# Forming the Strassen right-hand sums of the gate matmul during the last attention head, with the gate-phase order on ScalarE and VectorE rearranged

A Trainium2 kernel in raw Bass, reviewed for correctness before it was run.

## The reference

~~~python
import jax, jax.numpy as jnp
from jax import lax
import numpy as np
D_MODEL = 1024
BATCH = 1
SEQ = 1024
DEPTH = 1
HEAD_DIM = 64
FOX_HEADS = 8
DIL_GROUPS = ((128, 1), (512, 4), (2048, 16))
DIL_HEADS_PER_GROUP = 4
DIL_HEADS = DIL_HEADS_PER_GROUP * len(DIL_GROUPS)
D_FF = 4 * D_MODEL
ROPE_THETA = 500000.0
ROPE_DIM = HEAD_DIM // 4
Q_BLOCK = 128
EPS = 1e-6
NEG_INF = -1e30
FOX_W = FOX_HEADS * HEAD_DIM
DIL_W = DIL_HEADS * HEAD_DIM
DIL_OUT_W = DIL_HEADS_PER_GROUP * HEAD_DIM
IN_SPLIT_SIZES = (FOX_W, FOX_W, FOX_W, FOX_HEADS, DIL_W, DIL_W, DIL_W, D_MODEL, D_MODEL)
D_IN = sum(IN_SPLIT_SIZES)
kernel_name = 'hybrid_fox_dilated_gated_block'
def _rms_norm(x, g):
    xf = x.astype(jnp.float32)
    y = xf * lax.rsqrt(jnp.mean(xf * xf, axis=-1, keepdims=True) + EPS)
    return (y * g.astype(jnp.float32)).astype(x.dtype)
def _partial_rope(x, positions):
    half = ROPE_DIM // 2
    inv_freq = jnp.power(jnp.float32(ROPE_THETA), -jnp.arange(half, dtype=jnp.float32) * 2.0 / ROPE_DIM)
    ang = positions.astype(jnp.float32)[:, None] * inv_freq[None, :]
    cos = jnp.cos(ang)[None, :, None, :]
    sin = jnp.sin(ang)[None, :, None, :]
    xf = x.astype(jnp.float32)
    x1 = xf[..., :half]
    x2 = xf[..., half:ROPE_DIM]
    out = jnp.concatenate([x1 * cos - x2 * sin, x2 * cos + x1 * sin, xf[..., ROPE_DIM:]], axis=-1)
    return out.astype(x.dtype)
def _fox_attention(q, k, v, log_f):
    B, S, H, D = q.shape
    nb = S // Q_BLOCK
    scale = D ** -0.5
    F = jnp.cumsum(log_f, axis=1)
    F_k = jnp.transpose(F, (0, 2, 1))[:, :, None, :]
    k_pos = jnp.arange(S)
    q_blocks = jnp.swapaxes(q.reshape(B, nb, Q_BLOCK, H, D), 0, 1)
    F_blocks = jnp.swapaxes(F.reshape(B, nb, Q_BLOCK, H), 0, 1)
    def one_block(args):
        q_blk, F_blk, i = args
        s = jnp.einsum('bqhd,bkhd->bhqk', q_blk, k, preferred_element_type=jnp.float32) * scale
        s = s + jnp.transpose(F_blk, (0, 2, 1))[..., None] - F_k
        q_pos = i * Q_BLOCK + jnp.arange(Q_BLOCK)
        mask = k_pos[None, :] <= q_pos[:, None]
        s = jnp.where(mask[None, None], s, NEG_INF)
        p = jax.nn.softmax(s, axis=-1)
        return jnp.einsum('bhqk,bkhd->bqhd', p.astype(v.dtype), v)
    out = lax.map(one_block, (q_blocks, F_blocks, jnp.arange(nb)))
    return jnp.swapaxes(out, 0, 1).reshape(B, S, H, D)
def _dilated_group(q, k, v, window, dilation):
    B, S, H, D = q.shape
    L = S // dilation
    W = window // dilation
    blk = W
    Lp = -(-L // blk) * blk
    nb = Lp // blk
    N = B * dilation
    scale = D ** -0.5
    def to_sub(t):
        t = jnp.transpose(t.reshape(B, L, dilation, H, D), (0, 2, 1, 3, 4)).reshape(N, L, H, D)
        t = jnp.pad(t, ((0, 0), (0, Lp - L), (0, 0), (0, 0)))
        return t.reshape(N, nb, blk, H, D)
    def with_prev(t):
        prev = jnp.pad(t[:, :-1], ((0, 0), (1, 0), (0, 0), (0, 0), (0, 0)))
        return jnp.concatenate([prev, t], axis=2)
    qs = to_sub(q)
    k2 = with_prev(to_sub(k))
    v2 = with_prev(to_sub(v))
    s = jnp.einsum('nbqhd,nbkhd->nbhqk', qs, k2, preferred_element_type=jnp.float32) * scale
    a = jnp.arange(blk)
    kk = jnp.arange(2 * blk)
    bidx = jnp.arange(nb)
    diff = blk + a[:, None] - kk[None, :]
    key_idx = bidx[:, None] * blk - blk + kk[None, :]
    mask = ((diff >= 0) & (diff <= W))[None, :, :] & (key_idx >= 0)[:, None, :]
    s = jnp.where(mask[None, :, None], s, NEG_INF)
    m = jnp.max(s, axis=-1, keepdims=True)
    p = jnp.exp(s - m)
    denom = jnp.sum(p, axis=-1, keepdims=True)
    lse = (m + jnp.log(denom))[..., 0]
    out = jnp.einsum('nbhqk,nbkhd->nbqhd', (p / denom).astype(v.dtype), v2)
    out = out.reshape(N, Lp, H, D)[:, :L]
    out = jnp.transpose(out.reshape(B, dilation, L, H, D), (0, 2, 1, 3, 4)).reshape(B, S, H, D)
    lse = jnp.transpose(lse, (0, 1, 3, 2)).reshape(N, Lp, H)[:, :L]
    lse = jnp.transpose(lse.reshape(B, dilation, L, H), (0, 2, 1, 3)).reshape(B, S, H)
    return out, lse
def _dilated_mixture(q, k, v):
    outs, lses = [], []
    for g, (window, dilation) in enumerate(DIL_GROUPS):
        sl = slice(g * DIL_HEADS_PER_GROUP, (g + 1) * DIL_HEADS_PER_GROUP)
        o, lse = _dilated_group(q[:, :, sl], k[:, :, sl], v[:, :, sl], window, dilation)
        outs.append(o)
        lses.append(lse)
    outs = jnp.stack(outs, axis=0)
    alpha = jax.nn.softmax(jnp.stack(lses, axis=0), axis=0)
    return jnp.sum(alpha[..., None].astype(outs.dtype) * outs, axis=0)
def setup_inputs(seed: int = 0) -> dict:
    key = jax.random.key(seed)
    ks = jax.random.split(key, 12)
    f32 = jnp.float32
    def nrm(k, shape, fan_in):
        return jax.random.normal(k, shape, f32) * (fan_in ** -0.5)
    return {
        'x': jax.random.normal(ks[0], (BATCH, SEQ, D_MODEL), f32),
        'norm_attn_g': 1.0 + 0.02 * jax.random.normal(ks[1], (DEPTH, D_MODEL), f32),
        'w_in': nrm(ks[2], (DEPTH, D_MODEL, D_IN), D_MODEL),
        'b_forget': 2.0 + 0.5 * jax.random.normal(ks[3], (DEPTH, FOX_HEADS), f32),
        'w_branch_a': nrm(ks[4], (DEPTH, FOX_W, D_MODEL), FOX_W),
        'w_branch_b': nrm(ks[5], (DEPTH, DIL_OUT_W, D_MODEL), DIL_OUT_W),
        'w_out': nrm(ks[6], (DEPTH, D_MODEL, D_MODEL), D_MODEL),
        'norm_mlp_g': 1.0 + 0.02 * jax.random.normal(ks[7], (DEPTH, D_MODEL), f32),
        'w_up': nrm(ks[8], (DEPTH, D_MODEL, D_FF), D_MODEL),
        'w_down': nrm(ks[9], (DEPTH, D_FF, D_MODEL), D_FF),
        'norm_final_g': 1.0 + 0.02 * jax.random.normal(ks[10], (D_MODEL,), f32),
    }
def reference(x, norm_attn_g, w_in, b_forget, w_branch_a, w_branch_b, w_out,
              norm_mlp_g, w_up, w_down, norm_final_g):
    B, S, _ = x.shape
    positions = jnp.arange(S)
    split_points = [int(v) for v in np.cumsum(IN_SPLIT_SIZES)[:-1]]
    for l in range(DEPTH):
        h = _rms_norm(x, norm_attn_g[l])
        proj = h @ w_in[l]
        qa, ka, va, fa, qb, kb, vb, ga, gb = jnp.split(proj, split_points, axis=-1)
        log_f = jax.nn.log_sigmoid(fa.astype(jnp.float32) + b_forget[l].astype(jnp.float32))
        oa = _fox_attention(qa.reshape(B, S, FOX_HEADS, HEAD_DIM),
                            ka.reshape(B, S, FOX_HEADS, HEAD_DIM),
                            va.reshape(B, S, FOX_HEADS, HEAD_DIM), log_f)
        qb = _partial_rope(qb.reshape(B, S, DIL_HEADS, HEAD_DIM), positions)
        kb = _partial_rope(kb.reshape(B, S, DIL_HEADS, HEAD_DIM), positions)
        ob = _dilated_mixture(qb, kb, vb.reshape(B, S, DIL_HEADS, HEAD_DIM))
        ya = oa.reshape(B, S, FOX_W) @ w_branch_a[l]
        yb = ob.reshape(B, S, DIL_OUT_W) @ w_branch_b[l]
        mixed = jax.nn.sigmoid(ga) * ya + jax.nn.sigmoid(gb) * yb
        x = x + mixed @ w_out[l]
        h = _rms_norm(x, norm_mlp_g[l])
        x = x + jnp.square(jax.nn.relu(h @ w_up[l])) @ w_down[l]
    return _rms_norm(x, norm_final_g)
_drawn_inputs = setup_inputs
def setup_inputs(seed=0):
    import zlib
    import numpy as np
    out = dict(_drawn_inputs(seed))
    spreads = {}
    factors = {'norm_attn_g': 6.822, 'norm_mlp_g': 8.932, 'norm_final_g': 8.483}
    for name, (base, spread) in spreads.items():
        noise = np.random.default_rng([zlib.crc32(name.encode()), seed]).standard_normal(out[name].shape)
        drawn = base * np.exp(spread * noise) if base else spread * noise
        out[name] = __import__('jax').numpy.asarray(drawn.astype(out[name].dtype))
    for name, factor in factors.items():
        out[name] = (out[name] * factor).astype(out[name].dtype)
    return out
~~~

## The kernel before

This version passed the check below.

Parts that the change does not touch are left out, as marked.

~~~python
from contextlib import ExitStack
import concourse.bass as bass
from concourse import mybir
ALU = mybir.AluOpType
ACT = mybir.ActivationFunctionType
BF16 = mybir.dt.bfloat16
F32 = mybir.dt.float32
F32R = mybir.dt.float32r
AX_X = mybir.AxisListType.X
P = 128
D = 1024
S = 1024
KC = D // P
HD = 64
HALF = 512
EPS = 1e-6
BIG = 1e30
FOX_HEADS = 8
FOX_W = FOX_HEADS * HD
DILATIONS = (1, 4, 16)
DIL_W = 4 * HD * len(DILATIONS)
COL_FA = 3 * FOX_W
COL_QB = COL_FA + FOX_HEADS
COL_KB = COL_QB + DIL_W
COL_VB = COL_KB + DIL_W
COL_GA = COL_VB + DIL_W
COL_GB = COL_GA + D
QSCALE = float(HD) ** -0.5
FMAX = 3.0e38
FF_BLOCKS = 8
N_DIL = 2 * len(DILATIONS)
N_FOX = FOX_HEADS // 2
N_GATE = KC
CH0 = 1
CH_BR = CH0 + 3 * (N_DIL + N_FOX) + 4
CH_OUT = CH_BR + N_GATE
STEPS = 16
BLOCKS = STEPS // 2
MIX = N_DIL + N_FOX
UP = 16
OUT_ORDER = (0, 4, 1, 5, 2, 6, 3, 7)
NB = UP + 32
# ... lines 43 to 56 left out
NG = 6
# ... lines 58 to 60 left out
    if n == NG:
        return [(n - 1, P7), (n - 2, P3), (n - 1, P4), (n - 1, P3)]
    order = [(n, P1), (n - 1, P7), (n - 2, P3), (n, P6), (n - 1, P4), (n, P2), (n, P5)]
    return [x for x in order if x[0] >= 0]
G_PRODUCT = {x: i + 1 for i, x in enumerate(x for n in range(NG + 1) for x in gate_products(n))}
G_FORMS = [(0, 0), (0, 1), (0, 2), (1, 0), (1, 1)]
for _n in range(1, NG):
    G_FORMS += [x for x in ((_n + 1, 0), (_n, 2), (_n + 1, 1)) if x[0] < NG]
G_FORM = {x: i + 1 for i, x in enumerate(G_FORMS)}
def gate_sigmoids(n):
    if n == 0:
        return [(0, "11")]
    if n == NG:
        return [(n - 2, "12"), (n - 1, "22"), (n - 1, "21"), (n - 1, "12")]
    return [x for x in ((n - 1, "22"), (n - 2, "12"), (n - 1, "21"), (n, "11")) if x[0] >= 0]
G_SIG = {x: 4 + i + 1 for i, x in enumerate(x for n in range(NG + 1) for x in gate_sigmoids(n))}
G_SLOT = {"11": (0, 0), "21": (1, 1), "22": (2, 2), "12": (3, 4)}
GATE_STORES = (6, 6, 6, 3, 3, 1, 1, 2)
T_ORDER = ("t2", "t1", "t3", "t4")
T_FORM = {x: i + 1 for i, x in enumerate(T_ORDER)}
T_OPS = 8
N_HALF = 3 * (6 + 4) + 2
def gate_slot(q, what):
    return G_SLOT[what][q % 2]
def form_of(n):
    return n if n < UP else UP + (n - UP) // 2
N_FORM = form_of(NB - 1) + 1
def last_use(u, j):
    return PRODUCT[u if u < UP else 2 * u - UP + 1, j]
PRODUCT = {x: len(G_PRODUCT) + i + 1 for i, x in enumerate(x for n in range(NB + 1) for x in block_products(n))}
A_FORMS = [(0, 0), (0, 1), (0, 2), (1, 0), (1, 1)]
for _n in range(1, UP):
    A_FORMS += [(_n + 1, 0), (_n, 2), (_n + 1, 1)]
A_FORMS += [(UP, 2)] + [(u, b) for u in range(UP + 1, N_FORM) for b in range(3)]
A_FORM = {x: len(G_FORM) + i + 1 for i, x in enumerate(A_FORMS)}
H_FORMS = [(w, k) for k in range(3) for w in ("b11", "b21", "t2")]
H_FORMS += [("b11", 3), ("t13", 0), ("t13", 1), ("t13", 2), ("b21", 3), ("t2", 3), ("t13", 3), ("t4b", 0), ("t4b", 1),
            ("t4b", 2), ("t4b", 3)]
H_FORM = {x: len(T_FORM) + i + 1 for i, x in enumerate(H_FORMS)}
Y_ORDER = (4, 5, 6, 7, 0, 1, 2, 3)
Y_POOL = (2, 5)
D_ORDER = (P1, P6, P2, P5, P7, P4, P3)
D_FORM = {(c, j): 7 * c + i + 1 for c in range(8) for i, j in enumerate(D_ORDER)}
FINAL = [x for n in range(NB - 4, NB + 1) for x in ((n - 1, "22"), (n - 1, "12"), (n - 1, "21"), (n, "11"))
# ... lines 105 to 107 left out
def dn_forms(n):
    early = {UP + 2: [(1, P6)], UP + 3: [(1, P2), (1, P5)], UP + 4: [(1, P7), (1, P4), (1, P3)]}
    if n in early:
        return early[n]
    c, pos = divmod(n - UP, 4)
    c += 1 if pos else 0
    if c < 2 or c > 7:
        return []
    return [(c, j) for j in ((P3,), (P1, P6, P2), (P5,), (P7, P4))[pos]]
def group_steps(t):
# ... lines 118 to 120 left out
    groups = {N_DIL: ((u, 3), (u, 4), (u, 5), (u + 1, 0), (u + 1, 1)),
              N_DIL + 1: ((u, 2), (u, 3), (u, 4), (u, 5), (u + 1, 0)),
              N_DIL + 2: ((u, 1), (u, 2), (u, 3), (u, 4), (u, 5)),
              N_DIL + 3: ((u, 0), (u, 1), (u, 2), (u, 3))}[t]
    steps = (((0, 1, 2, 3), (4, 5, 6, 7), (8, 9, 10, 11), (12, 13, 14, 15)) if t == MIX - 1
             else ((0, 1, 2), (3, 4, 5), (6, 7, 8), (9, 10, 11), (12, 13, 14, 15)))
    return [(u, g, x) for (u, g), x in zip(groups, steps)]
def groups_ended(G):
    t, s = divmod(G - 1, STEPS)
    return [(u, g) for u, g, steps in group_steps(t) if s == steps[-1]]
WIDE_ORDER = ((2, 0), (0, 0), (2, 1), (0, 1), (1, 0), (1, 1))
SUM_ORDER = ((0, 0), (0, 1), (1, 0), (1, 1))
WEIGH_STEPS = {(N_DIL, 2): 0, (N_DIL, 3): 1, (N_DIL, 8): 2, (N_DIL, 9): 3, (N_DIL + 1, 5): 4, (N_DIL + 1, 8): 5}
SUM_STEPS = {(N_DIL, 3): 0, (N_DIL, 10): 1, (N_DIL + 1, 6): 2, (N_DIL + 1, 13): 3}
SECOND_BANK = {N_DIL: (N_DIL + 1, 4), N_DIL + 1: (N_DIL + 2, 3), N_DIL + 2: (N_DIL + 3, 2), N_DIL + 3: (N_DIL + 4, 0)}
HI_STEPS = {(N_DIL, 5): 24, (N_DIL, 11): 25, (N_DIL + 1, 2): 26, (N_DIL + 1, 8): 27, (N_DIL + 1, 13): 28,
            (N_DIL + 2, 4): 29, (N_DIL + 2, 10): 30, (N_DIL + 3, 2): 31, (N_DIL + 3, 9): 32}
LO_STEPS = {(N_DIL, 6): (24, 0), (N_DIL, 7): (24, 1), (N_DIL, 13): (25, 0), (N_DIL, 14): (25, 1),
# ... lines 139 to 141 left out
K_HI_STEPS = {N_DIL: (3, 4), N_DIL + 1: (6, 10), N_DIL + 2: (6, 8)}
K_LO_STEPS = {N_DIL: (4, 5), N_DIL + 1: (11, 12), N_DIL + 2: (9, 10)}
ROTATE_OPS = {3: (0,), 4: (1,), 5: (2, 3), 6: (4, 5), 7: (6, 7), 9: (8,), 10: (9,), 11: (10, 11),
# ... lines 145 to 151 left out
def block_keys(B):
    t, b = divmod(B, BLOCKS)
    keys = [[j for j, _ in key_tiles(t, b // 2 * 2 + e)] for e in range(2)]
    both = [j for j in keys[0] if j in keys[1]]
# ... lines 156 to 191 left out
def build(nc, x, g_attn, w_in, b_forget, w_branch, w_out, g_mlp, w_up, w_down, g_final, rope, f_rows, r_rows, m_rows, a_rows, x_mid, hidden, sg, out):
# ... lines 193 to 199 left out
    with ExitStack() as ctx:
        def sb(name, shape, dt):
            return ctx.enter_context(nc.sbuf_tensor(name, shape, dt))
        def sem(name):
            return ctx.enter_context(nc.semaphore(name))
# ... lines 205 to 218 left out
        up_t13 = [at(f"up_t13_{k}", [P, 2, 2, HALF], F32R, 8 * k) for k in range(4)]
        up_t4b = at("up_t4b", [P, 2, 2, 4, HALF], F32R, 32)
        HI_KB = ((184, 192, 200), (154, 158, 162))
        LO_KB = ((188, 196, 206), (144, 180, 148))
        a_hi_t = [[at(f"a_hi{s}_{b}", [P, 2 + b // 2, HALF], F32R, HI_KB[s][b]) for b in range(3)] for s in range(2)]
        a_lo_t = [[at(f"a_lo{s}_{b}", [P, 2 + b // 2, HALF], F32R, LO_KB[s][b]) for b in range(3)] for s in range(2)]
        a_raw_t = [[at(f"a_raw{s}_{b}", [P, 2 + b // 2, HALF], F32, LO_KB[s][b]) for b in range(3)] for s in range(2)]
        spare = [at(f"spare{i}", [P, 3, HALF], F32, 168 + 6 * i) for i in range(2)]
        FORM_KB = (64, 80, 96, 0, 16, 32, 48)
        dn_b = [at(f"dn_b{j}", [P, 2, 2, 2, HALF], F32R, FORM_KB[j]) for j in range(7)]
        dn_raw = [at(f"dn_raw{j}", [P, 2, 2, 2, HALF], F32, FORM_KB[j]) for j in range(7)]
        f_sq = at("f_sq", [P, 4, HALF], F32, FORM_KB[P1])
        f_acc = at("f_acc", [P, 1024], F32, FORM_KB[P6])
        f_g = at("f_g", [P, 1024], F32, FORM_KB[P6] + 4)
        y_tile = [at(f"y{i}", [P, 1024], F32, FORM_KB[(P2, P5, P7, P4)[i // 2]] + 4 * (i % 2))[:] for i in range(8)]
        gt_b = [at(f"gt_b{j}", [P, 2, 4, HALF], F32R, 64 + 16 * j) for j in range(3)]
        gt_raw = [at(f"gt_raw{j}", [P, 2, 4, HALF], F32, 64 + 16 * j) for j in range(3)]
        t1_raw = at("t1_raw", [P, 4, HALF], F32, 128)
        stage4 = at("stage4", [P, 4, HALF], F32, 128)
        stage5 = sb("stage5", [P, HALF], F32)
        inv_last = at("inv_last", [P, 1024], F32, 206)
        gate_old = at("gate_old", [P, 1024], F32, 180)
        raw_b = [at(f"raw_b{i}", [P, 768], F32, 168 + 3 * i) for i in range(2)]
        wsp_b = [at(f"wsp_b{i}", [P, 2, 768], F32R, 184 + 6 * i) for i in range(2)]
        sgl = [at(f"sgl{i}", [P, 2, 1024], F32, 196 + 8 * i) for i in range(2)]
        ident = sb("ident", [P, P], F32)
        ident_b = sb("ident_b", [P, P], BF16)
        diag_b = sb("diag_b", [P, P], BF16)
        dil_bias = sb("dil_bias", [P, 3, P], F32)
        mean_w = sb("mean_w", [P, P], F32)
        st_rows = sb("st_rows", [P, len(DILATIONS) * P], F32)
        o_part = sb("o_part", [P, 2 * P], F32)
        inv_rows = sb("inv_rows", [P, P], F32)
        dil_stat = sb("dil_stat", [P, len(DILATIONS) * 64], F32)
        fox_stat = sb("fox_stat", [P, 2, STEPS * N_FOX], F32)
        rowinv = sb("rowinv", [P, STEPS * N_FOX], F32)
        xstat = sb("xstat", [P, KC], F32)
        xrstd = sb("xrstd", [P, KC], F32)
# ... lines 257 to 261 left out
        PS = [ctx.enter_context(nc.psum_tensor(f"ps{i}", [P, 1024], F32)) for i in range(4)]
# ... lines 263 to 286 left out
        def evacuated(u, g):
            if u <= N_DIL:
                return 6 * u + g - (1 if g else 0)
            second = (*SECOND_BANK.values(), (N_DIL + 1, 1))
            ends = (u, g) in second or divmod(6 * u + g - 1, 6) in second
            return 6 * u + g - (1 if ends else 0)
        pso = PS[3][:, 0:HALF]
# ... lines 294 to 304 left out
        def score_bias(G, n):
            t, s = divmod(G, STEPS)
            if t >= N_DIL:
                return fbias[t % 2][:, head_of(s), 0:n * P]
# ... lines 309 to 324 left out
        def stat(G, w):
            t, s = divmod(G, STEPS)
            if t >= N_DIL:
                c = (t - N_DIL) * STEPS + head_of(s) * 8 + query_tile(s)
# ... lines 329 to 363 left out
        forget = [x_tile(i)[0:FOX_HEADS] for i in range(4, 8)]
        left, right = slice(0, HALF), slice(HALF, 2 * HALF)
        def ps_bank(i):
            return PS[i // 2][:, (i % 2) * HALF:(i % 2 + 1) * HALF]
# ... lines 368 to 535 left out
        def _(sp):
            def load_chunk(slot, src, dst=None):
                dst = raw[slot][:, :] if dst is None else dst[:, :]
                n = src.shape[1] * src.shape[2]
                sp.dma_start(dst[:, 0:n].rearrange("p (k c) -> p k c", k=src.shape[1]), src).then_inc(w_in_s[slot], 16)
            def load_bias(f):
                for h in range(2):
                    sp.dma_start(fbias[f % 2][:, h, :],
                                 f_rows[2 * f + h:2 * f + h + 1, :].broadcast_to((P, S))).then_inc(fbias_in[f % 2], 16)
            def spread_inverses(f):
# ... lines 546 to 548 left out
                sp.wait_ge(inv_stored, 16 * (f + 1))
                sp.wait_ge(vt_done, 2 * min(N_DIL + f + 2, MIX))
                for h in range(2):
                    sp.dma_start((inv_wide if f < N_FOX - 1 else inv_last[:, :])[h * HD:(h + 1) * HD, :],
# ... lines 553 to 583 left out
            for c in range(2, CH_BR):
# ... lines 585 to 616 left out
                if c == CH0 + 3 * MIX:
                    sp.wait_ge(max_done, STEPS * (MIX - 2))
                    load_bias(3)
                sp.wait_ge(w_lo, c - 1)
# ... lines 621 to 661 left out
            def store_t(q):
                sp.wait_ge(t_ok, 4 * q + 1)
                sp.dma_start(hidden[q, P7], t3).then_inc(t3_out, 16)
                sp.wait_ge(t_ok, 4 * q + 2)
                sp.dma_start(hidden[q, P6], t2).then_inc(t2_out, 16)
                sp.wait_ge(t_ok, 4 * q + 3)
                sp.dma_start(hidden[q, P5], u12).then_inc(t1_out, 16)
                sp.wait_ge(t_ok, 4 * q + 4)
                sp.dma_start(hidden[q, P4], t4).then_inc(t4_out, 16)
            def store_u21(q):
                sp.wait_ge(u21_ok, q + 1)
# ... lines 673 to 696 left out
            def load_sig(m):
# ... lines 698 to 706 left out
                sp.dma_start(sgl[m % 2][:, :, :], sg[m].rearrange("a p c -> p a c")).then_inc(sgl_in[m % 2], 16)
            sp.wait_ge(norm_ok, N_FOX - 1)
            sp.wait_ge(vt_done, 2 * MIX)
            load_ga(0, "a11")
            load_ga(0, "a12")
            store_plain(0, gate0[0])
            sp.wait_ge(tr_done, units_before(STEPS * MIX))
            load_ga(0, "a21")
            load_ga(0, "a22")
# ... lines 716 to 893 left out
        N_CONST = 8 + 2 + 1 + 1 + 2 + 1
        @block.tensor
        def _(pe):
            def products_by_chunk(ps, w, mv, ready, n0):
# ... lines 898 to 904 left out
                return ins
            def split_products(ps, w, mv, ks):
                ins = None
                for half in range(2):
# ... lines 909 to 965 left out
            def scores(G):
# ... lines 967 to 982 left out
                for c0 in range(0, end, 4):
# ... lines 984 to 992 left out
                    for m, (lt, rh, oo) in enumerate(ops):
                        ins = pe.matmul(oo, lt, rh, start=(m == 0), stop=(m == len(ops) - 1), skip_group_check=True)
                ins.then_inc(qk_done, 1)
            def transposes(G):
                pe.wait_ge(exp_done, G + 1)
                if G % STEPS == 3:
                    pe.wait_ge(v_lo, 2 * (G // STEPS) + 2)
                for n, (a, b) in enumerate(units_of(G)):
# ... lines 1001 to 1006 left out
                    ins.then_inc(tr_done, 1)
            def inverse_rows(f):
                pe.wait_ge(inv_done, f + 1)
                pe.wait_ge(on_done, BLOCKS * (N_DIL + f + 1) - (1 if f < N_FOX - 1 else 0))
                pe.transpose(inv_bank, rowinv[:, f * STEPS:(f + 1) * STEPS], ident[:]).then_inc(inv_ok, 1)
            def values(B):
# ... lines 1013 to 1026 left out
            def value_transposes(t, part):
# ... lines 1028 to 1035 left out
                ins.then_inc(vt_done, 1)
            def mixer_steps(first, last, between):
                for G in range(first, last + 2):
                    if G < last:
# ... lines 1040 to 1072 left out
            C = CH0 + 3 * MIX
            def plain_gate(n, half, ks):
                cols = slice(half * HALF, (half + 1) * HALF)
                for k in ks:
# ... lines 1077 to 1080 left out
            def first_gate():
                pe.wait_ge(exp_done, STEPS * MIX)
                pe.wait_ge(w_lo, C + 3)
                plain_gate(0, 0, range(3))
            mixer_steps(STEPS * N_DIL, STEPS * MIX, first_gate)
            for n in range(2):
                if n == 1:
                    pe.wait_ge(w_lo, C + 4)
                for half in range(2):
# ... lines 1090 to 1092 left out
                    elif n == 0:
                        inverse_rows(N_FOX - 1)
            pe.wait_ge(pt_lo, units_before(STEPS * MIX))
            def gate_b(j, part, k):
                if j == P1:
# ... lines 1098 to 1105 left out
            def gate_product(q, j):
                b, i = form_place(j)
                pe.wait_ge(a_lo, G_FORM[q, b])
                if j in (P6, P5, P7, P4):
                    pe.wait_ge(hf_lo, T_FORM[{P6: "t2", P5: "t1", P7: "t3", P4: "t4"}[j]])
                if j == P1:
                    pe.wait_ge(sig_ok, 3 if q < 2 else G_SIG[q - 2, "21"])
# ... lines 1113 to 1216 left out
            def product(n, j):
# ... lines 1218 to 1252 left out
                for k in range(ks):
                    if n == 0:
                        pe.wait_ge(hf_lo, H_FORM[{P1: "b11", P2: "b21", P6: "t2", P5: "t13", P7: "t13", P4: "t4b",
                                                  P3: "t4b"}[j], k])
                    for m, (wp, mp) in enumerate(((0, 0), (0, 1), (1, 0))):
# ... lines 1258 to 1289 left out
        def _(act):
# ... lines 1291 to 1391 left out
            def probs_hi(G):
                for n, (a, b) in enumerate(units_of(G)):
# ... lines 1394 to 1396 left out
                    act.copy(pt_tiles(G, 0, a, b),
                             tr_bank(G, u)[:, 0:(b - a) * P].rearrange("p (j c) -> p j c", c=P)
                             ).then_inc(pt_hi, 1)
            def inverse_rows(f):
                act.wait_ge(inv_ok, f + 1)
                after(act, inv_stored, 16 * f)
# ... lines 1403 to 1408 left out
            def side_work(G):
                t, s = divmod(G, STEPS)
                if t < N_DIL:
                    if s in (2, 7, 13):
# ... lines 1413 to 1417 left out
                if s in K_HI_STEPS.get(t, ()):
                    k_stack(t + 1, K_HI_STEPS[t].index(s))
            def mixer_steps(first, last):
                for G in range(first, last + 3):
                    t, s = divmod(G, STEPS)
                    if first < G <= last:
                        for u, g in groups_ended(G):
                            raw_evacuate(u, g)
                    if G % 2 == 0 and first <= G - 4 < last:
                        if s == 2 and first and G < last:
                            inverse_rows(t - N_DIL - 1)
                        if G == STEPS * N_DIL + 2 and not first:
                            act.wait_ge(stat_t, 1)
                            act.copy(st_rows[0:64, :], PS[0][0:64, 0:3 * P]).then_inc(stat_out, 1)
                        out_part((G - 4) // 2)
                    if first < G <= last and groups_ended(G):
                        side_work(G - 1)
                    if G < last and G // 2 + 1 < BLOCKS * MIX:
                        query_hi(G // 2 + 1, G % 2)
                    if first <= G - 1 < last:
                        probs_hi(G - 1)
                    if G < last:
                        exps(G)
                        if s in (1, 2):
# ... lines 1442 to 1454 left out
            raw_evacuate(0, 5)
            mixer_steps(0, STEPS * N_DIL)
            split_hi(CH0 + 3 * N_DIL + 4)
            raw_evacuate(N_DIL + 1, 0)
# ... lines 1459 to 1463 left out
            act.wait_ge(alpha_f, 2)
            mixer_steps(STEPS * N_DIL, STEPS * MIX)
            act.wait_ge(pv_done, BLOCKS * MIX)
            act.wait_ge(on_done, BLOCKS * MIX)
            def gate_form_hi(q, b):
                if b == 0:
# ... lines 1470 to 1479 left out
                act.copy(a_hi_t[q % 2][b][:], src[:]).then_inc(a_hi, 1)
            def t_hi(what):
                if what == "t1":
                    act.wait_ge(w_used, CH_BR)
                act.wait_ge(h_sum, {"t2": 6, "t1": 4, "t3": 5, "t4": 8}[what])
                if what == "t1":
                    ins = act.copy(hspl[:, 0, 0:4, HALF:2 * HALF], t1_raw[:])
                else:
                    j = ("t2", "t3", "t4").index(what)
                    ins = act.copy(gt_b[j][:, 0, :, :], gt_raw[j][:, 1, :, :])
                ins.then_inc(hf_hi, 1)
# ... lines 1491 to 1495 left out
            def place_free(q, what):
# ... lines 1497 to 1499 left out
                elif gate_slot(q, what) < 4:
                    act.wait_ge(hf_lo, T_FORM["t1"])
            def gate_s2(q):
                act.wait_ge(done, G_PRODUCT[q, P6])
# ... lines 1504 to 1516 left out
                    act.wait_ge(done, G_PRODUCT[q, P4])
                    place_free(q, what)
                    src = bank_a(q)
                else:
                    act.wait_ge(c12_ok if what == "12" else c22_ok, q + 1)
                    src = place
                act.activation(place, src, ACT.Sigmoid).then_inc(sig_ok, 1)
            def branch_hi(k):
                act.wait_ge(done, G_PRODUCT[NG - 1, (P6, P7, P4)[k // 2]])
                if k < 4:
                    act.wait_ge(norm_ok, k + 1)
                src = keep[:, k * 1024:(k + 1) * 1024] if k < 4 else ob[:, (k - 4) * 1024:(k - 3) * 1024]
                act.copy(br_in[:, 0, k, :], src).then_inc(br_hi, 1)
            C = CH0 + 3 * MIX
            act.wait_ge(raw_out, 6 * MIX + 4)
            split_hi(C + 3)
            for x in gate0:
                act.activation(x, x, ACT.Sigmoid).then_inc(sig_ok, 1)
            gate_form_hi(0, 0)
            inverse_rows(N_FOX - 1)
            gate_form_hi(0, 1)
            act.wait_ge(w_used, C + 3)
            act.wait_ge(q_lo, BLOCKS * MIX)
            act.activation(gate_old[:, :], PS[0][:], ACT.Sigmoid).then_inc(sig_ok, 1)
            gate_form_hi(0, 2)
            t_hi("t2")
            act.wait_ge(w_used, C + 4)
            act.wait_ge(x_back[7], 16)
            act.activation(gate_old[:, :], PS[1][:], ACT.Sigmoid).then_inc(sig_ok, 1)
            t_hi("t1")
            gate_s1(0)
            t_hi("t3")
            gate_form_hi(1, 0)
            gate_sigmoid(0, "11")
            gate_s2(0)
            gate_form_hi(1, 1)
            t_hi("t4")
            for n in range(1, NG):
                more = n + 1 < NG
                gate_s1(n)
                if more:
                    gate_form_hi(n + 1, 0)
                gate_s3(n - 1)
                gate_form_hi(n, 2)
                for q, what in gate_sigmoids(n)[:-2]:
                    gate_sigmoid(q, what)
                gate_s2(n)
                gate_sigmoid(n - 1, "21")
                if more:
                    gate_form_hi(n + 1, 1)
# ... lines 1567 to 1603 left out
            def h_hi(what, k):
                if what == "b11":
                    act.wait_ge(h_scaled, 2 * k + 1)
                    ins = act.copy(up_b[0][:, 0, k, :], h_tile(k, 0)[:, left])
                elif what == "b21":
                    act.wait_ge(h_scaled, 2 * k + 2)
                    ins = act.copy(up_b[1][:, 0, k, :], h_tile(k, 1)[:, left])
                elif what == "t2":
                    act.wait_ge(h_sum, T_OPS + 5 * k + 2)
                    ins = act.copy(up_b[2][:, 0, k, :], up_t2[:, 1, k, :])
# ... lines 1614 to 1792 left out
        def _(dve):
# ... lines 1794 to 1866 left out
            def query_lo(B):
                t, b = divmod(B, BLOCKS)
                row = 64 * (b % 2)
                cols = slice(b // 2 * 2 * P, (b // 2 + 1) * 2 * P)
                dve.wait_ge(q_hi, 2 * B + 1)
                dve.scalar_tensor_tensor(out=q_st(B)[row:row + 64, 1, :], in0=q_raw(t)[row:row + 64, cols], scalar=-QSCALE,
# ... lines 1873 to 1880 left out
            def maxes(G):
                n = len(tiles_of(G))
                dve.wait_ge(qk_done, G + 1)
                if G >= STEPS * N_DIL and G % STEPS == 0:
                    f = G // STEPS - N_DIL
# ... lines 1886 to 1896 left out
            def inverses(f):
                dve.wait_ge(exp_done, STEPS * (N_DIL + f + 1))
                cols = slice(f * STEPS, (f + 1) * STEPS)
                dve.reciprocal(rowinv[:, cols], fox_stat[:, 1, cols]).then_inc(inv_done, 1)
            def outs(B):
                t, b = divmod(B, BLOCKS)
                row = 64 * (b % 2)
                dst = dil_out(t // 2, t % 2) if t < N_DIL else keep[:, (t - N_DIL) * 1024:(t - N_DIL + 1) * 1024]
                dve.wait_ge(op_done, B + 1)
                after(dve, comb_ok, t - N_DIL + 1)
                dve.tensor_tensor(pair_tokens(dst[row:row + 64], t, b // 2), pair_view(o_bank(B)[row:row + 64, :], t),
                                  pair_view(o_part[row:row + 64, :], t), ALU.add).then_inc(on_done, 1)
            def weigh(n):
# ... lines 1910 to 1912 left out
            def sum_group(n):
                g, pair = SUM_ORDER[n]
                dst = dil_out(2, pair)
                dve.wait_ge(weighted, WIDE_ORDER.index((g, pair)) + 1)
                after(dve, comb_ok, n - 1)
                dve.tensor_tensor(dst, dst, dil_out(g, pair), ALU.add).then_inc(comb_ok, 1)
            def normalise(f):
                dve.wait_ge(inv_in, 32 * (f + 1))
                dve.wait_ge(on_done, BLOCKS * (N_DIL + f + 1))
                o = keep[:, f * 1024:(f + 1) * 1024]
                dve.tensor_tensor(o, o, inv_wide if f < N_FOX - 1 else inv_last[:, :], ALU.mult).then_inc(norm_ok, 1)
            def side_work(G):
                t, s = divmod(G, STEPS)
                u = t + 1
                jobs = []
                if t == MIX - 1 and s == 10:
                    jobs += [lambda: split_lo(CH0 + 3 * t + 5, 0), lambda: split_lo(CH0 + 3 * t + 5, 1)]
                if t < N_DIL:
# ... lines 1931 to 1943 left out
                return jobs
            def mixer_steps(first, last):
                for G in range(first, last + 3):
                    t, s = divmod(G, STEPS)
                    if G % 2 == 0 and first <= G - 4 < last:
                        outs((G - 4) // 2)
                    jobs = side_work(G) if G < last else []
                    if G < last:
                        maxes(G)
                    for job in jobs[:1]:
                        job()
                    if first <= G - 1 < last:
                        probs_lo(G - 1)
                        if first and G > first and s == 0:
                            inverses(t - N_DIL - 1)
                    if G < last and G % 2 == 0 and G // 2 + 1 < BLOCKS * MIX:
                        query_lo(G // 2 + 1)
                    if s in (1, 2) and G < last:
                        values_lo(t, s - 1)
                    for job in jobs[1:]:
                        job()
                    if G < last and (t, s) in WEIGH_STEPS:
                        weigh(WEIGH_STEPS[t, s])
                    if G < last and (t, s) in SUM_STEPS:
                        sum_group(SUM_STEPS[t, s])
            for n in range(8):
                rotate(0, 0, n // 4, n % 4)
            split_lo(3)
            k_stack(0, 0)
            k_stack(0, 1)
            for n in range(8):
                rotate(0, 1, n // 4, n % 4)
            split_lo(4)
            query_lo(0)
            mixer_steps(0, STEPS * N_DIL)
            split_lo(CH0 + 3 * N_DIL + 4)
            dve.wait_ge(tr_done, units_before(STEPS * N_DIL))
            dve.memset(q_fox[0:64, 1, 1, :].bitcast(F32), 0.0)
            dve.wait_ge(stat_in, 48)
            link(dve.tensor_tensor(by_phase(top, 1), by_phase(group_stat(0, 0).rearrange("p r l -> p (r l)"), 1),
                                   group_stat(1, 0), ALU.min))
            link(dve.tensor_tensor(by_phase(top, 2), by_phase(top, 2), group_stat(2, 0), ALU.min))
            for g in range(3):
                ins = dve.tensor_tensor(by_phase(mix_e[:, g, :], g), by_phase(top, g), group_stat(g, 0), ALU.subtract)
            ins.then_inc(alpha_f, 1)
            dve.wait_ge(lexp_ok, 1)
            for g in range(3):
                ins = dve.tensor_tensor(by_phase(mix_r[:, g, :], g), by_phase(mix_e[:, g, :], g), group_stat(g, 1), ALU.mult)
            link(ins)
            link(dve.tensor_tensor(top, mix_r[:, 0, :], mix_r[:, 1, :], ALU.add))
            link(dve.tensor_tensor(top, top, mix_r[:, 2, :], ALU.add))
            link(dve.reciprocal(top, top))
            for g in range(3):
                ins = dve.tensor_tensor(alpha[:, g, :], mix_e[:, g, :], top, ALU.mult)
            ins.then_inc(alpha_f, 1)
            split_lo(CH0 + 3 * N_DIL + 5)
            mixer_steps(STEPS * N_DIL, STEPS * MIX)
            def add(out, a, b, op=ALU.add):
                return dve.tensor_tensor(out, a, b, op)
            def gate_sums(q):
                a = {x: ga_block(q, x) for x in ("a11", "a12", "a21", "a22", "s1", "s2", "s3", "s4")}
                dve.wait_ge(a_in[q % 2], 64 * (q // 2 + 1))
                if q == 1:
                    dve.wait_ge(x_back[7], 32)
                elif q >= 2:
                    dve.wait_ge(done, G_PRODUCT[q - 2, P5])
                add(a["s1"], a["a21"], a["a22"]).then_inc(a_sum, 1)
                dve.wait_ge(a_sum, 4 * q + 1)
                add(a["s3"], a["a11"], a["a21"], ALU.subtract).then_inc(a_sum, 1)
                add(a["s2"], a["s1"], a["a11"], ALU.subtract).then_inc(a_sum, 1)
                dve.wait_ge(a_sum, 4 * q + 3)
                add(a["s4"], a["a12"], a["s2"], ALU.subtract).then_inc(a_sum, 1)
            def gate_form_lo(q, b):
                dve.wait_ge(a_hi, G_FORM[q, b])
                dve.wait_ge(a_sum, 4 * q + 4)
                src = spare[q % 2] if b == 2 else a_raw_t[q % 2][b]
                add(a_lo_t[q % 2][b][:], src[:], a_hi_t[q % 2][b][:].bitcast(F32), ALU.subtract).then_inc(a_lo, 1)
            l2, l3, l4 = (x[:, 1, :, :] for x in gt_raw)
            z = t1_raw[:, :, :]
            def h_block(e, half):
                return (hspl[:, part, 4 * e:4 * e + 4, half * HALF:(half + 1) * HALF].bitcast(F32) for part in range(2))
            t_steps = [0]
            def t_step(ins):
                t_steps[0] += 1
                ins.then_inc(h_sum, 1)
                dve.wait_ge(h_sum, t_steps[0])
            def t_lo(what):
                dve.wait_ge(hf_hi, T_FORM[what])
                if what == "t1":
                    ins = add(hspl[:, 1, 0:4, HALF:2 * HALF], z, hspl[:, 0, 0:4, HALF:2 * HALF].bitcast(F32), ALU.subtract)
                else:
                    j = ("t2", "t3", "t4").index(what)
                    ins = add(gt_b[j][:, 1, :, :], gt_raw[j][:, 1, :, :], gt_b[j][:, 0, :, :].bitcast(F32), ALU.subtract)
                ins.then_inc(hf_lo, 1)
            def gate_c22(q):
                dve.wait_ge(done, G_PRODUCT[q, P5])
                dve.wait_ge(s3_ok, q + 1)
                o = gate_stage(q, "22")
                add(o, o, bank_c(q)).then_inc(c22_ok, 1)
            def gate_c12(q):
                dve.wait_ge(done, G_PRODUCT[q, P3])
                dve.wait_ge(s2_ok, q + 1)
                o = gate_stage(q, "12")
                add(o, o, bank_c(q)).then_inc(c12_ok, 1)
            def branch_lo(k):
                dve.wait_ge(br_hi, k + 1)
                src = keep[:, k * 1024:(k + 1) * 1024] if k < 4 else ob[:, (k - 4) * 1024:(k - 3) * 1024]
                add(br_in[:, 1, k, :], src, br_in[:, 0, k, :].bitcast(F32), ALU.subtract).then_inc(br_lo, 1)
            C = CH0 + 3 * MIX
            dve.wait_ge(pv_done, BLOCKS * MIX)
            t_step(add(l3, *h_block(0, 1)))
            t_step(add(z, *h_block(0, 0)))
            t_step(add(l2, *h_block(1, 1)))
            split_lo(C + 3)
            t_step(add(z, l3, z, ALU.subtract))
            t_step(add(l3, l2, l3, ALU.subtract))
            t_step(add(l2, l2, z, ALU.subtract))
            gate_sums(0)
            gate_form_lo(0, 0)
            normalise(N_FOX - 1)
            t_step(add(l4, *h_block(1, 0)))
            t_step(add(l4, l4, l2, ALU.subtract))
            gate_form_lo(0, 1)
            t_lo("t2")
            t_lo("t1")
            gate_form_lo(0, 2)
            gate_sums(1)
            gate_form_lo(1, 0)
            t_lo("t3")
            gate_form_lo(1, 1)
            t_lo("t4")
            for n in range(1, NG):
                more = n + 1 < NG
                if more:
                    gate_sums(n + 1)
                gate_c22(n - 1)
                if more:
                    gate_form_lo(n + 1, 0)
                if n >= 2:
                    gate_c12(n - 2)
                gate_form_lo(n, 2)
                if more:
                    gate_form_lo(n + 1, 1)
                else:
                    split_lo(CH_BR)
                    branch_lo(0)
                    split_lo(CH_BR + 1)
                    branch_lo(1)
# ... lines 2092 to 2160 left out
            def h_t1(k):
                dve.wait_ge(hf_lo, H_FORM["b11", k])
                dve.wait_ge(h_sum, T_OPS + 5 * k + 3)
                t = h_tile(k, 0)
# ... lines 2165 to 2169 left out
            def h_lo(what, k):
                dve.wait_ge(hf_hi, H_FORM[what, k])
                if what == "b11":
                    out, src = up_b[0], h_tile(k, 0)[:, left]
                elif what == "b21":
                    out, src = up_b[1], h_tile(k, 1)[:, left]
                elif what == "t2":
                    dve.wait_ge(h_sum, T_OPS + 5 * k + 3)
                    out, src = up_b[2], up_t2[:, 1, k, :]
# ... lines 2179 to 2196 left out
            for n in range(KC - 1):
                if n in (2, 4, 6):
                    k = n // 2 - 1
                    h_t2a(k)
                    h_t2b(k)
                    h_lo("b11", k)
                    h_lo("b21", k)
                    h_t4(k)
                    h_lo("t2", k)
                    h_t1(k)
                    h_t3(k)
# ... lines 2208 to 2442 left out
def kernel(**inputs):
# ... lines 2444 to 2471 left out
    args = [nc.dram_tensor(f"in_{k}", a.shape, mybir.dt.from_np(a.dtype), kind="ExternalInput").ap()
            for k, a in arrays.items()]
    out = nc.dram_tensor("out_y", (S, D), F32, kind="ExternalOutput").ap()
    f_rows = nc.dram_tensor("f_rows", (FOX_HEADS, S), F32, kind="Internal").ap()
    r_rows = nc.dram_tensor("r_rows", (FOX_HEADS, S), F32, kind="Internal").ap()
    x_mid = nc.dram_tensor("x_mid", (KC, P, S), F32, kind="Internal").ap()
    sg = nc.dram_tensor("sg", (KC, 2, P, S), F32, kind="Internal").ap()
    hidden = nc.dram_tensor("hidden", (UP, 7, P, HALF), F32, kind="Internal").ap()
    m_rows = nc.dram_tensor("m_rows", (len(DILATIONS), 8 * S), F32, kind="Internal").ap()
    a_rows = nc.dram_tensor("a_rows", (len(DILATIONS), 32, P), F32, kind="Internal").ap()
# ... lines 2482 to 2485 left out
~~~

## The change

The gate products need sums `t1`..`t4` of the four blocks of the split activations `hspl`. This version rebuilds blocks b11 and b12 in half-block pieces at four VectorE steps of the last head, using two new views `b11_raw` and `b12_raw`. Block b22 is rebuilt as soon as the last scores are done, so less remains between the mixer and the first gate product. The hi/lo splits are then reordered on both engines to t2, t3, t1, t4, with `T_ORDER` updated to match, and the t4 sum moves to just before its own split.

~~~diff
--- before.py
+++ after.py
@@ -75,9 +75,10 @@
     return [x for x in ((n - 1, "22"), (n - 2, "12"), (n - 1, "21"), (n, "11")) if x[0] >= 0]
 G_SIG = {x: 4 + i + 1 for i, x in enumerate(x for n in range(NG + 1) for x in gate_sigmoids(n))}
 G_SLOT = {"11": (0, 0), "21": (1, 1), "22": (2, 2), "12": (3, 4)}
 GATE_STORES = (6, 6, 6, 3, 3, 1, 1, 2)
-T_ORDER = ("t2", "t1", "t3", "t4")
+T_ORDER = ("t2", "t3", "t1", "t4")
+BLOCK_STEPS = {(MIX - 1, 1): 0, (MIX - 1, 7): 1, (MIX - 1, 9): 2, (MIX - 1, 13): 3}
 T_FORM = {x: i + 1 for i, x in enumerate(T_ORDER)}
 T_OPS = 8
 N_HALF = 3 * (6 + 4) + 2
 def gate_slot(q, what):
@@ -233,8 +234,10 @@
         y_tile = [at(f"y{i}", [P, 1024], F32, FORM_KB[(P2, P5, P7, P4)[i // 2]] + 4 * (i % 2))[:] for i in range(8)]
         gt_b = [at(f"gt_b{j}", [P, 2, 4, HALF], F32R, 64 + 16 * j) for j in range(3)]
         gt_raw = [at(f"gt_raw{j}", [P, 2, 4, HALF], F32, 64 + 16 * j) for j in range(3)]
         t1_raw = at("t1_raw", [P, 4, HALF], F32, 128)
+        b11_raw = at("b11_raw", [P, 4, HALF], F32, 64)
+        b12_raw = at("b12_raw", [P, 4, HALF], F32, 196)
         stage4 = at("stage4", [P, 4, HALF], F32, 128)
         stage5 = sb("stage5", [P, HALF], F32)
         inv_last = at("inv_last", [P, 1024], F32, 206)
         gate_old = at("gate_old", [P, 1024], F32, 180)
@@ -1531,22 +1534,22 @@
             act.wait_ge(raw_out, 6 * MIX + 4)
             split_hi(C + 3)
             for x in gate0:
                 act.activation(x, x, ACT.Sigmoid).then_inc(sig_ok, 1)
+            inverse_rows(N_FOX - 1)
+            t_hi("t2")
             gate_form_hi(0, 0)
-            inverse_rows(N_FOX - 1)
             gate_form_hi(0, 1)
             act.wait_ge(w_used, C + 3)
             act.wait_ge(q_lo, BLOCKS * MIX)
             act.activation(gate_old[:, :], PS[0][:], ACT.Sigmoid).then_inc(sig_ok, 1)
             gate_form_hi(0, 2)
-            t_hi("t2")
+            t_hi("t3")
             act.wait_ge(w_used, C + 4)
             act.wait_ge(x_back[7], 16)
             act.activation(gate_old[:, :], PS[1][:], ACT.Sigmoid).then_inc(sig_ok, 1)
             t_hi("t1")
             gate_s1(0)
-            t_hi("t3")
             gate_form_hi(1, 0)
             gate_sigmoid(0, "11")
             gate_s2(0)
             gate_form_hi(1, 1)
@@ -1965,8 +1968,12 @@
                     if G < last and (t, s) in WEIGH_STEPS:
                         weigh(WEIGH_STEPS[t, s])
                     if G < last and (t, s) in SUM_STEPS:
                         sum_group(SUM_STEPS[t, s])
+                    if G < last and (t, s) in BLOCK_STEPS:
+                        half_block(BLOCK_STEPS[t, s])
+                    if G == STEPS * MIX:
+                        right_block()
             for n in range(8):
                 rotate(0, 0, n // 4, n % 4)
             split_lo(3)
             k_stack(0, 0)
@@ -1996,9 +2003,8 @@
             for g in range(3):
                 ins = dve.tensor_tensor(alpha[:, g, :], mix_e[:, g, :], top, ALU.mult)
             ins.then_inc(alpha_f, 1)
             split_lo(CH0 + 3 * N_DIL + 5)
-            mixer_steps(STEPS * N_DIL, STEPS * MIX)
             def add(out, a, b, op=ALU.add):
                 return dve.tensor_tensor(out, a, b, op)
             def gate_sums(q):
                 a = {x: ga_block(q, x) for x in ("a11", "a12", "a21", "a22", "s1", "s2", "s3", "s4")}
@@ -2021,8 +2027,19 @@
             l2, l3, l4 = (x[:, 1, :, :] for x in gt_raw)
             z = t1_raw[:, :, :]
             def h_block(e, half):
                 return (hspl[:, part, 4 * e:4 * e + 4, half * HALF:(half + 1) * HALF].bitcast(F32) for part in range(2))
+            b11, b12 = b11_raw[:, :, :], b12_raw[:, :, :]
+            def half_block(n):
+                e, part = divmod(n, 2)
+                ks = slice(2 * part, 2 * part + 2)
+                dst = (b11, b12)[e]
+                ins = add(dst[:, ks, :], *(x[:, ks, :] for x in h_block(0, e)))
+                if part:
+                    t_step(ins)
+            def right_block():
+                dve.wait_ge(qk_done, STEPS * MIX)
+                t_step(add(l2, *h_block(1, 1)))
             t_steps = [0]
             def t_step(ins):
                 t_steps[0] += 1
                 ins.then_inc(h_sum, 1)
@@ -2048,30 +2065,28 @@
             def branch_lo(k):
                 dve.wait_ge(br_hi, k + 1)
                 src = keep[:, k * 1024:(k + 1) * 1024] if k < 4 else ob[:, (k - 4) * 1024:(k - 3) * 1024]
                 add(br_in[:, 1, k, :], src, br_in[:, 0, k, :].bitcast(F32), ALU.subtract).then_inc(br_lo, 1)
+            mixer_steps(STEPS * N_DIL, STEPS * MIX)
             C = CH0 + 3 * MIX
             dve.wait_ge(pv_done, BLOCKS * MIX)
-            t_step(add(l3, *h_block(0, 1)))
-            t_step(add(z, *h_block(0, 0)))
-            t_step(add(l2, *h_block(1, 1)))
             split_lo(C + 3)
-            t_step(add(z, l3, z, ALU.subtract))
-            t_step(add(l3, l2, l3, ALU.subtract))
+            t_step(add(z, b12, b11, ALU.subtract))
+            t_step(add(l3, l2, b12, ALU.subtract))
             t_step(add(l2, l2, z, ALU.subtract))
             gate_sums(0)
             gate_form_lo(0, 0)
+            gate_form_lo(0, 1)
+            t_lo("t2")
             normalise(N_FOX - 1)
+            t_lo("t3")
+            gate_sums(1)
+            t_lo("t1")
+            gate_form_lo(0, 2)
+            gate_form_lo(1, 0)
+            gate_form_lo(1, 1)
             t_step(add(l4, *h_block(1, 0)))
             t_step(add(l4, l4, l2, ALU.subtract))
-            gate_form_lo(0, 1)
-            t_lo("t2")
-            t_lo("t1")
-            gate_form_lo(0, 2)
-            gate_sums(1)
-            gate_form_lo(1, 0)
-            t_lo("t3")
-            gate_form_lo(1, 1)
             t_lo("t4")
             for n in range(1, NG):
                 more = n + 1 < NG
                 if more:
~~~

## The check

The check is the build for the chip, then a run in the instruction-level simulator with its race detector on. The run must end, and the outputs must be finite and agree with the reference within bounds. The ways it can end:

A. it passes
B. a data race: two accesses to the same memory (SBUF, PSUM or DRAM) that nothing orders, a PSUM bank conflict among them
C. a semaphore race: a wait that different increments can meet, or an increment or clear that is not ordered with a wait and can change what the wait sees
D. deadlock or hang: instructions wait on each other for ever, whether the build finds the cycle, the simulator stops, or the run times out
E. NaN or inf turns up in an output or on the way
F. wrong values: finite, but they differ from the reference by more than the check allows
G. a read of memory that was never written or still holds another tile's data, or an access out of bounds
H. the build refuses the kernel: no space, an operand or instruction that the hardware rules do not allow, or a check of the builder such as low-precision accumulation
I. the chip stops the program with an error

## The review, before the run

**In-place sums, highest risk.** `gt_b[j]` and `gt_raw[j]` are both placed at `64 + 16 * j` KB. So `l2 = gt_raw[0][:, 1]` (72–80 KB) is the same memory as `gt_b[0][:, 1]`. `t_lo("t2")` computes `add(gt_b[j][:, 1], gt_raw[j][:, 1], gt_b[j][:, 0], subtract)`. After it runs, l2 holds only the residue t2 − hi(t2).

In the old order, `t_step(add(l4, l4, l2, ALU.subtract))` ran before `t_lo("t2")`, so t4 = b21 − t2. In the new order, `t_lo("t2")` follows `gate_form_lo(0, 1)`, and the two l4 steps come after `gate_form_lo(1, 1)`. VectorE executes in that order, so t4 becomes b21 − lo(t2), which is nearly b21. The MLP half keeps the needed order: `h_t4(k)` precedes `h_lo("t2", k)`.

No synchronisation tool would notice. Both instructions are on VectorE, and the `t_step` after `add(l4, *h_block(1, 0))` waits on a later instruction, so the write is ordered before the read.

Size of the error: P4 multiplies a22 by t4 for all six q.
- h has a spread near 6.8, because `norm_attn_g` is scaled by 6.822.
- t2 is a signed sum of three blocks, so its spread is about 11.8.
- Over 512 terms with weights of variance 1/1024, the error in the logit is about 8.

It reaches every output block that uses P4, which is a quarter of each Strassen gate. The sigmoids there are essentially unrelated to the right ones, yet finite.

**b11 at 64–72 KB.** It is written at steps 1 and 7 of the last head, after `maxes(G)` has waited `qk_done >= G + 1`, so the previous head's scores are done. The wait in `right_block` suggests 64–80 KB holds the two key stacks, with the even one free by then. The allocation lines are not shown. ScalarE overwrites b11 in `t_hi("t2")` only at `h_sum >= 6`, and z, its last reader, is step 4.

**b12 at 196–204 KB.** It overlaps `a_raw_t[0][1]` (196–200) and `a_hi_t[0][2]` (200–206).
- A DMA of a12 into 196 would be a race. However, `gate_sums(1)` waits on `x_back[7]`, which protects `gate_old` at 180, the place of `a_raw_t[1][1]`. That suggests form 1 holds sums written by VectorE, after z and l3 have read b12.
- `inv_last` starts at 206, so it does not overlap.
- This is the main unseen risk for a race.

**l2 before pv_done.** `right_block` waits `qk_done >= STEPS * MIX`, and l3, z and l4 are still written after `pv_done`. This is acceptable if 72–80 KB is only a score operand.

**h_sum counts.** The increments are b11 1, b12 2, b22 3, t1 4, t3 5, t2 6, then l4 7 and 8. `t_hi` waits 6, 4, 5 and 8, so the numbers still match. The first half of each block has no increment, but the second half follows it on the same engine and is waited on.

**hf_hi / hf_lo.** Both engines now go t2, t3, t1, t4, equal to `T_ORDER`. PE and `place_free` index `T_FORM`, so they follow. The order of `a_hi` and `a_lo` is still (0,0), (0,1), (0,2), (1,0), (1,1).

**Deadlock.** `t_lo("t1")` now sits behind `gate_sums(1)`, which needs `x_back[7] >= 32`. That needs the second `gate_old` sigmoid, which sits ahead of `t_hi("t1")` on ScalarE; its own waits are on the plain gates and the store of the first `gate_old`, and the ScalarE work ahead of it needs only VectorE steps that stand before `gate_sums(1)`. ScalarE reaches `gate_form_hi(1, 1)` before `t_hi("t4")`, and VectorE needs it before the l4 steps. No cycle found. `normalise` after `t_lo("t2")` needs only the inverse rows, now earlier on ScalarE, and still precedes `gate_form_lo(0, 2)`, which overwrites `inv_last`.

**Python.** The helpers are defined before the second `mixer_steps` call, and the first call never reaches `BLOCK_STEPS` or `STEPS * MIX`. Shapes match: [P, 2, 512] halves of [P, 4, 512].

**hspl.** t1 overwrites the b12 part only after `w_used >= CH_BR`, and the l4 steps read rows 4–7 left, which nothing has touched.

Least trust: the t4 subtraction now placed after `t_lo("t2")`.

A 4%, B 8%, C 1%, D 3%, E 1%, F 81%, G 1%, H 1%, I 0%.

Forecast: F.

## The result

The version read memory that it had not written, or went out of bounds.

~~~text
RuntimeError: Attempt to read data for sbuf tensor gt_raw0_118 (id: 75) accessed memory that's potentially conflicting with
  - gt_b0_115 (line 208, 
~~~

## The repair

A later version passed the same check. Against the failing version:

~~~diff
--- before.py
+++ after.py
@@ -2067,31 +2067,31 @@
                 src = keep[:, k * 1024:(k + 1) * 1024] if k < 4 else ob[:, (k - 4) * 1024:(k - 3) * 1024]
                 add(br_in[:, 1, k, :], src, br_in[:, 0, k, :].bitcast(F32), ALU.subtract).then_inc(br_lo, 1)
             mixer_steps(STEPS * N_DIL, STEPS * MIX)
             C = CH0 + 3 * MIX
             dve.wait_ge(pv_done, BLOCKS * MIX)
             split_lo(C + 3)
             t_step(add(z, b12, b11, ALU.subtract))
             t_step(add(l3, l2, b12, ALU.subtract))
             t_step(add(l2, l2, z, ALU.subtract))
+            t_step(add(l4, *h_block(1, 0)))
+            t_step(add(l4, l4, l2, ALU.subtract))
             gate_sums(0)
             gate_form_lo(0, 0)
             gate_form_lo(0, 1)
             t_lo("t2")
             normalise(N_FOX - 1)
             t_lo("t3")
             gate_sums(1)
             t_lo("t1")
             gate_form_lo(0, 2)
             gate_form_lo(1, 0)
             gate_form_lo(1, 1)
-            t_step(add(l4, *h_block(1, 0)))
-            t_step(add(l4, l4, l2, ALU.subtract))
             t_lo("t4")
             for n in range(1, NG):
                 more = n + 1 < NG
                 if more:
                     gate_sums(n + 1)
                 gate_c22(n - 1)
                 if more:
                     gate_form_lo(n + 1, 0)
                 if n >= 2:
~~~

## Which parts matter

Each of these was run through the same check:

- only the part of the repair at lines 2076 to 2076 (from `gate_sums(0)`) of the failing version: failed with a data race ("RaceCondition: Single-core race (core 0) / WRITE(gt_raw2_120) without proper synchronization with prior op READ(gt_raw2_120) which is Activation instruction #783, but this WRITE is only synchronized with Activation instructions through #782. / Prior Instruction I-12951 : ACT TensorCopy wait:S[h_sum]>=8 out=[dt.float32r@gt_b2_117_set:[[4096, 128], [1, 2048]]] in=[dt.float32@gt_raw2_120_set+2048:[[4096, 128], [1, 2048]]]  update:S[hf_hi]++1")
- only the part of the repair at lines 2087 to 2088 (from `t_step(add(l4, *h_block(1, 0)))`) of the failing version: deadlocked ("DeadlockException: Deadlock detected! / simulate(): machine quiescent with 31 timeline(s) still parked — deadlock: /   core 0 I-1257: parked on SemWait { wait: SyncWait { sync_type: semaphore, id: 109, ant_name: Some("table_in"), wait_mode: sem_ge_imm, wait_value: Some(64), wait_reg: None }, receive_overhead_ns: 8 }")

## Why

**The fault.** Two names cover the same bytes:

`gt_b = [at(f"gt_b{j}", [P, 2, 4, HALF], F32R, 64 + 16 * j) for j in range(3)]`
`gt_raw = [at(f"gt_raw{j}", [P, 2, 4, HALF], F32, 64 + 16 * j) for j in range(3)]`

Each part is 4 × 512 × 4 bytes = 8 KB per partition. So `l2`, which is `gt_raw[0][:, 1]`, and `gt_b[0][:, 1]` are both 72–80 KB. For j = 0, `t_lo("t2")` reads `gt_raw[j][:, 1, :, :]` and writes `gt_b[j][:, 1, :, :]`. It replaces the sum t2 by the low residue of t2.

VectorE's order in the failing version is:
1. `t_step(add(l2, l2, z, ALU.subtract))` writes t2 as `gt_raw0`.
2. `t_lo("t2")` overwrites it as `gt_b0`.
3. After `gate_form_lo(1, 1)`, `t_step(add(l4, l4, l2, ALU.subtract))` reads `l2` as `gt_raw0`.

Step 3 reads, under one name, bytes last written under the other. That is the message: a read of `gt_raw0_118` conflicting with `gt_b0_115`. In the version before, the l4 steps stood ahead of `t_lo("t2")`.

The message as printed does not name the reading instruction. The other reads of `gt_raw0` in the printed code all precede the overwrite. They are the l3 and l2 steps, `t_hi("t2")` (which `t_lo("t2")` waits for through `hf_hi`) and `t_lo("t2")` itself. `t_hi("t2")` writes only `gt_b[0][:, 0]`, at 64–72 KB.

**The repair.** It moves the two l4 lines to just after the l2 step, and changes nothing else. `l2` then still holds t2 when t4 = b21 − t2 is formed. The `h_sum` waits make the second subtraction complete before `t_lo("t2")` is reached. This cures the value and does not merely silence the check: the operand is again the full sum.

The two parts are one move, and the runs show that neither works alone.

- **Insertion only.** The l4 pair runs twice. The first pair makes increments 7 and 8, so ScalarE's `t_hi("t4")`, the copy waiting `S[h_sum]>=8`, may read `gt_raw2` at +2048. The leftover `add(l4, *h_block(1, 0))` then writes the same bytes. On ScalarE `t_hi("t4")` directly follows `gate_form_hi(1, 1)`, and the leftover write follows `gate_form_lo(1, 1)`, whose wait on ScalarE is for that form and not for the copy after it. This fits "through #782" against the reader #783.
- **Removal only.** The shown steps give `h_sum` six increments. In code order, ScalarE's `t_hi("t4")` comes after `gate_form_hi(1, 1)` and waits for 8. VectorE's `t_lo("t4")` comes after `gate_form_lo(1, 1)` and waits for `hf_hi` 4. The printed waits on `T_OPS + 5 * k` and more place the further `h_sum` increments in the MLP half, after `t_lo("t4")`; the lines that make them are not printed. So ScalarE waits for increments that VectorE no longer makes in time, and VectorE waits for ScalarE. The printed part of that message names only a wait on `table_in`, so this cycle comes from the code.

**Unrelated.** `T_ORDER`, `BLOCK_STEPS`, `b11_raw`, `b12_raw`, `right_block` and the new ScalarE order all stay in the version that passed.

**Not settled.** How far the outputs would have been off was not run, because the simulator stopped at the read.

## On a chip

By the code, yes: VectorE would read the low residue of t2 in place of t2, so the operand `t4` would be close to b21 and the products that use it finite but wrong. Nothing shown says that a chip checks which name last wrote a byte, so no error should be expected there. No chip run is shown.

## The review in hindsight

The review named the cause, down to the two lines and the overlapping addresses, but chose F where the result is G.

The deciding step was to notice that `gt_b[j]` and `gt_raw[j]` both sit at `64 + 16 * j`. From that it concluded "After it runs, l2 holds only the residue t2 − hi(t2)", and it then compared the place of the l4 steps before and after the change.

The letter went wrong at "No synchronisation tool would notice." That holds for ordering, since both instructions are on VectorE and the `t_step` wait on the first l4 sum stands between them; the engine alone would not be enough, because the Trainium skill's page on VectorE reports stale same-engine reads where no semaphore is waited on. The review then took it that nothing would object until the outputs were compared, and gave G 1%. Case G also covers a read of memory that "still holds another tile's data". The facts for it were already in the review: the last write to 72–80 KB goes through `gt_b[0]`, and the later read goes through `gt_raw[0]`. `t_lo` itself reads the high part back through the name that wrote it, as `gt_b[j][:, 0, :, :].bitcast(F32)`.

Its estimate of the output error describes what would follow without that check, and was not run. Its other clearances agree with the version that passed, which keeps all the rest of the change.

## What to carry to other kernels

When a change reorders in-place steps, list for each overwritten buffer every later reader of the old contents, including readers that use another name at the same address. Two instructions on one engine can be perfectly ordered, with a wait between them, and still be in the wrong order, so a clean semaphore account does not close the question. Here the simulator stopped the stale read through an aliased name at the read, before any output was compared. A step that counts in a semaphore must be moved whole: duplicated here it raced, and deleted it deadlocked.
